# A change to a kernel

A Trainium2 kernel in raw Bass. Each change is traced through the code before it is run; then its result is given, and at the end why.

## The inputs

From the reference program:

~~~python
D_MODEL = 1024
BATCH = 1
SEQ = 512
DEPTH = 1
GDN_HEADS = 4
GDN_HEAD_DIM = 128
GDN_WIDTH = GDN_HEADS * GDN_HEAD_DIM
CONV_WIDTH = 4
CHUNK = 64
SWA_HEADS = 8
SWA_HEAD_DIM = 64
SWA_WIDTH = SWA_HEADS * SWA_HEAD_DIM
DILATED_CONFIGS = ((128, 1), (512, 4), (2048, 16))
BAND_BLOCK = 128
MIX_WIDTH = GDN_WIDTH + SWA_WIDTH
IN_SIZES = (3 * GDN_WIDTH, GDN_WIDTH, GDN_HEADS, GDN_HEADS, SWA_WIDTH, SWA_WIDTH, SWA_WIDTH)
IN_COLS = sum(IN_SIZES)
IN_SPLITS = tuple(int(c) for c in np.cumsum(IN_SIZES)[:-1])
D_FF = 2816
FFN_CONV_WIDTH = 3
RMS_EPS = 1e-6
L2_EPS = 1e-6
SSM_GROUP = 16
SSM_STATE = 64
SSM_WIDTH = D_MODEL // 2
SSM_GROUPS = SSM_WIDTH // SSM_GROUP
HEAD_DIM = 64
N_HEADS = D_MODEL // HEAD_DIM
N_KV = N_HEADS // 4
HPG = N_HEADS // N_KV
ATTN_WIDTH = N_HEADS * HEAD_DIM
KV_WIDTH = N_KV * HEAD_DIM
CMP_BLOCK = 32
CMP_STRIDE = 16
CMP_HIDDEN = 4 * HEAD_DIM
SLC_BLOCK = 64
SLC_TOPK = 16
WINDOW = 512
Q_CHUNK = 64
FORCED_SCORE = 1e4
N_GROUPS = 4
EPS = 1e-6
def setup_inputs(seed=0):
    out = dict(first_inputs(seed))
    for name, value in second_inputs(seed + 1).items():
        if name != "x":
            out[name + "_2"] = value
    return out
def setup_inputs(seed=0):
    import zlib
    import numpy as np
    out = dict(_drawn_inputs(seed))
    spreads = {}
    factors = {'ln1': 2.932,
     'gdn_norm': 5.278,
     'ln2': 3.687,
     'ada_b_2': 3.891,
     'norm1_g_2': 8.0,
     'ssm_lam_re_2': 8.0,
     'ssm_lam_im_2': 5.3,
     'ssm_log_dt_2': 5.835,
     'ssm_b_re_2': 7.019,
     'ssm_b_im_2': 7.405,
     'ssm_c_re_2': 8.0,
     'ssm_c_im_2': 7.351,
     'nsa_cmp_pos_2': 8.0,
     'norm2_g_2': 3.656,
     'moe_b_group_2': 8.0,
     'moe_b_expert_2': 8.0,
     'final_g_2': 2.786}
    for name, (base, spread) in spreads.items():
        noise = np.random.default_rng([zlib.crc32(name.encode()), seed]).standard_normal(out[name].shape)
        drawn = base * np.exp(spread * noise) if base else spread * noise
        out[name] = __import__('jax').numpy.asarray(drawn.astype(out[name].dtype))
    for name, factor in factors.items():
        out[name] = (out[name] * factor).astype(out[name].dtype)
    return out
~~~

## The kernel

This version passes the check below. Parts that the changes do not touch are left out, as marked.

~~~python
import math
from contextlib import ExitStack
import numpy as np
import concourse.bass as bass
from concourse import mybir
F32 = mybir.dt.float32
ALU = mybir.AluOpType
ACT = mybir.ActivationFunctionType
AX = mybir.AxisListType.X
NEG = -1e30
U32 = mybir.dt.uint32
F32R = mybir.dt.float32r
NSLOT = 4
NEXP = 32
NDYN = 7
NBLK = NEXP + NDYN
# ... lines 17 to 19 left out
BASE = 40612
def layout(items):
    at, n = {}, 0
    for name, *shape in items:
        w = int(np.prod(shape))
        at[name] = (n, shape)
# ... lines 26 to 64 left out
class Engine:
    def __init__(self, e, sem):
        self.e, self.sem, self.n, self.seen, self.load = e, sem, 0, {}, 0.0
    def wait(self, *toks):
        for t in toks:
            if t is None:
                continue
            if isinstance(t, list):
                self.wait(*t)
                continue
            sem, v = t
            if v > self.seen.get(sem.name, 0):
                self.e.wait_ge(sem, v)
                self.seen[sem.name] = v
    def mark(self, ins):
        ins.then_inc(self.sem, 1)
        self.n += 1
        return (self.sem, self.n)
    def last(self):
        return (self.sem, self.n) if self.n else None
    def __call__(self, fn, *toks):
        self.wait(*toks, self.last())
        return self.mark(fn(self.e))
def program(nc, I, out, dbg=None, stop=None):
# ... lines 89 to 91 left out
    with ctx:
        M = ctx.enter_context(nc.sbuf_tensor("arena", [128, BASE], F32))
        PS = ctx.enter_context(nc.psum_tensor("banks", [128, 8, 512], F32))
        V = Engine(nc.vector, sem("s_v"))
        A = Engine(nc.scalar, sem("s_a"))
        G = Engine(nc.gpsimd, sem("s_g"))
        PE = Engine(nc.tensor, sem("s_pe"))
        SY = Engine(nc.sync, sem("s_sy"))
        compute = [V, A, G, PE]
# ... lines 101 to 103 left out
        top = [0]
        ext = {"at": BASE, "tensor": None}
        upper = []
        def open_upper(name, shape, dtype):
            own = ExitStack()
            t = own.enter_context(nc.sbuf_tensor(f"{name}{len(kept)}", shape, dtype))
            kept.append(name)
            upper.append(own)
            return t
# ... lines 113 to 120 left out
        def open_plain(at):
            ext["at"] = at
            ext["tensor"] = open_upper("plain", [128, ARENA - at], F32)
# ... lines 124 to 130 left out
        def alloc(*shape):
            n = int(np.prod(shape))
            if top[0] < BASE < top[0] + n:
                top[0] = ext["at"]
            o = top[0]
            top[0] += n
            assert top[0] <= ARENA, top[0]
            return view(o, *shape)
        def view(o, *shape):
            n = int(np.prod(shape))
            if o < BASE:
                assert o + n <= BASE, (o, n)
                ap = M[:, o:o + n]
            else:
                ap = ext["tensor"][:, o - ext["at"]:o - ext["at"] + n]
            if len(shape) == 2:
                ap = ap.rearrange("p (a b) -> p a b", a=shape[0])
            elif len(shape) == 3:
                ap = ap.rearrange("p (a b c) -> p a b c", a=shape[0], b=shape[1])
            return ap
# ... lines 151 to 155 left out
        def take():
            for _ in range(8):
                b = bank_at[0]
                bank_at[0] = (b + 1) % 8
                if not bank_held[b]:
                    bank_held[b] = True
                    PE.wait(bank_free[b])
                    return b, PS[:, b, :]
            raise RuntimeError("banks")
        def give(b, *toks):
            bank_held[b] = False
            bank_free[b] = list(toks)
        ring = [view(alloc_o, SLOT) for alloc_o in range(0, NSLOT * SLOT, SLOT)]
        top[0] = NSLOT * SLOT
        ring_sem = [sem(f"s_w{i}") for i in range(NSLOT)]
        ring_n = [0] * NSLOT
        ring_free = [[] for _ in range(NSLOT)]
        ring_at = [0]
        def stream(src):
            s = next(x % NSLOT for x in range(ring_at[0], ring_at[0] + NSLOT) if ring_free[x % NSLOT] is not None)
            ring_at[0] = (s + 1) % NSLOT
            SY.wait(ring_free[s])
            ring_free[s] = None
            n = src.shape[-1]
            nc.sync.dma_start(ring[s][:, 0:n], src).then_inc(ring_sem[s], 16)
            ring_n[s] += 16
            return s, ring[s], (ring_sem[s], ring_n[s])
        def stream_rows(rows, offset, done, *toks):
            s = next(x % NSLOT for x in range(ring_at[0], ring_at[0] + NSLOT) if ring_free[x % NSLOT] is not None)
            ring_at[0] = (s + 1) % NSLOT
            G.wait(ring_free[s], *toks)
            ring_free[s] = None
            nc.gpsimd.indirect_dma_start(out=ring[s], out_offset=None, in_=rows, in_offset=offset).then_inc(done, 16)
            return s, ring[s]
        def unload(s, tok):
            ring_free[s] = [tok]
        def reserve(slots, *engines):
            for s in slots:
                for e in engines:
                    e.wait(ring_free[s])
                ring_free[s] = None
            return slots[0] * SLOT
        def give_back(slots, *toks):
            for s in slots:
                ring_free[s] = list(toks)
        dma_n = [0]
        def fetch(dst, src, *toks):
# ... lines 203 to 205 left out
            nc.scalar.dma_start(dst, src).then_inc(s, 16)
            return (s, 16)
        stores = []
        def store(dst, src, *toks):
            s = sem(f"s_o{len(stores)}")
            SY.wait(*toks)
            nc.sync.dma_start(dst, src).then_inc(s, 16)
            stores.append((s, 16))
        def fence():
            toks = [e.last() for e in compute]
            for e in compute:
                e.wait(*toks)
        def dump(name, ap, *toks):
            if dbg is not None and name in dbg:
                if len(ap.shape) == 3:
                    ap = ap.rearrange("p a b -> p (a b)")
                store(dbg[name], ap, *toks, *[e.last() for e in compute])
                for e in compute:
# ... lines 224 to 230 left out
        def evac(dst, src, *toks, scale=None, bias=None, eng=None):
            n = int(np.prod(src.shape[1:]))
            e = eng or pick(n / 0.96 + 130, n / 1.2 + 190)
            if e is A:
                if bias is not None:
                    return A(lambda e: e.activation(dst, src, ACT.Identity, bias=bias,
                                                    scale=1.0 if scale is None else scale), *toks)
                return A(lambda e: e.activation(dst, src, ACT.Copy, scale=1.0 if scale is None else scale), *toks)
            if scale is None and bias is None:
                return V(lambda e: e.tensor_copy(dst, src), *toks)
            if bias is None:
                return V(lambda e: e.tensor_scalar(dst, src, scale, None, ALU.mult), *toks)
            return V(lambda e: e.tensor_scalar(dst, src, scale, bias, ALU.mult, ALU.add), *toks)
        def group(o, pairs):
            n = len(pairs)
            for k, (l, r) in enumerate(pairs):
                ins = nc.tensor.matmul(o, l, r, start=(k == 0), stop=(k == n - 1))
            return ins
# ... lines 249 to 252 left out
        def part(base, at, name):
            o, shape = at[name]
# ... lines 255 to 260 left out
        K = {n: part(cst, CONST_AT, n) for n, *_ in CONST_ITEMS}
        C = {n: part(col, COLS_AT, n) for n, *_ in COLS_ITEMS}
# ... lines 263 to 267 left out
        ss, r4 = small[:, 0:4], small[:, 4:8]
        mod = alloc(48)
        cs = alloc(8)
        sc1 = alloc(8)
        sc2 = alloc(8)
        for e in compute:
            e.wait(t_cst, t_col)
        def rstd(r, ss, width, eps, *toks):
            n = r.shape[-1]
            m, q = rs_tmp[:, 0:n], rs_tmp[:, 16:16 + n]
            t = V(lambda e: e.tensor_scalar(m, ss, 1.0 / width, eps, ALU.mult, ALU.add), *toks)
# ... lines 279 to 284 left out
        def row_rstd(x, junk, ss, r, tx):
            tx = tx if isinstance(tx, list) and len(tx) == 4 else [tx] * 4
            for t in (0, 2, 1, 3):
                if t % 2:
                    tv = V(lambda e: e.tensor_tensor_reduce(junk[1], x[:, t, :], x[:, t, :], 1.0, 0.0, ALU.mult,
                                                            ALU.add, ss[:, t:t + 1]), tx[t])
                else:
                    ta = A(lambda e: e.activation(junk[0], x[:, t, :], ACT.Square, accum_out=ss[:, t:t + 1]), tx[t])
            return rstd(r, ss, 1024.0, 1e-6, ta, tv)
        def to_fm(src, dst, nf, tok, scale=None, bias=None, at=0):
            done = []
            for f in range(nf):
                b, p = take()
                PE.wait(tok)
                for t in range(4):
                    ins = tp(p[:, t * 128:(t + 1) * 128], src[:, t, f * 128:(f + 1) * 128])
                tt = PE.mark(ins)
                te = evac(dst[:, at + f, :], p, tt, scale=None if scale is None else scale[:, f:f + 1],
                          bias=None if bias is None else bias[:, f:f + 1])
                give(b, te)
                done.append(te)
            return done
        def to_hx(src, tok, scale, bias=None, tmps=None):
            H = parts["hx"]
            done, tl = [], {}
            for f in range(8):
                b, p = take()
                PE.wait(tok)
                for t in range(4):
# ... lines 314 to 320 stand in the diff
                    give(b, te)
                else:
                    m = tmps[f % 4]
                    te = V(lambda e: e.tensor_scalar(m, p, scale[:, f:f + 1], bias[:, f:f + 1], ALU.mult, ALU.add),
                           tt, tl.get(f - 4))
                    give(b, te)
                    th_ = A(lambda e: e.activation(hi, m, ACT.Copy), te)
                    te = (G if f % 2 else V)(lambda e: e.tensor_tensor(lo, m, hi.bitcast(F32), ALU.subtract), th_)
                    tl[f] = te
                done.append(te)
            return done
        def split(src, tok, eng):
            i = parts["at"]
            parts["at"] = (i + 1) % 4
            hi, lo = parts["u"][:, i, 0, :], parts["u"][:, i, 1, :]
            t = A(lambda e: e.activation(hi, src, ACT.Copy), tok, parts["free"][i])
            return hi, lo, eng(lambda e: e.tensor_tensor(lo, src, hi.bitcast(F32), ALU.subtract), t), i
        later = []
        def flush():
            while later:
                later.pop(0)()
        def gemm4(w, tw, act, nk, tokens, banks=None, first=True, last=True, weng=(V, V)):
            if banks is None:
                while sum(bank_held) > 4:
                    later.pop(0)()
                banks = [take() for _ in range(4)]
            read = {}
            for k in range(nk):
                wh, wl, wt, wi = split(w[:, k, :], tw, weng[k % 2])
                read[k % 2] = wt
                ah, al, at, ai = act(k)
                if k >= nk // 4:
                    for _ in range(-(-len(later) // (nk - k))):
                        later.pop(0)()
                PE.wait(at, wt)
                sh, sl_, mh, ml = (ah, al, wh, wl) if tokens else (wh, wl, ah, al)
                for i in range(4):
                    q = slice(128 * i, 128 * i + 128)
                    o = banks[i][1]
                    nc.tensor.matmul(o, sh[:, q], mh, start=first and k == 0, stop=False)
                    nc.tensor.matmul(o, sh[:, q], ml, start=False, stop=False)
                    ins = nc.tensor.matmul(o, sl_[:, q], mh, start=False, stop=last and k == nk - 1)
                t = PE.mark(ins)
                parts["free"][wi] = t
                if ai is not None:
                    parts["free"][ai] = t
            return banks, PE.last(), list(read.values())
# ... lines 368 to 370 left out
        def of_tiles(src, tok, eng=None):
            return lambda k: split(src[:, k, :], tok, eng or G)
        def hx_group(o, q, small_w):
            H = parts["hx"]
            return group(o, [(H[:, m, k, q].bitcast(F32), small_w[:, k, :]) for k in range(8) for m in range(2)])
        x_v = lambda name: I[name].rearrange("(t p) d -> p t d", p=128)
        pbase = top[0]
        yT = alloc(8, 512)
        x = view(pbase, 4, 1024)
# ... lines 380 to 384 left out
        mark1 = top[0]
        o_z = reserve([3], V, A)
# ... lines 387 to 390 left out
        tx = []
        for t in range(4):
            s_x = sem(f"s_x{t}")
            nc.sync.dma_start(x[:, t, :], x_v("x")[:, t, :]).then_inc(s_x, 16)
            tx.append((s_x, 16))
        tr = row_rstd(x, jk(cT), ss, r4, tx)
        for t in range(4):
            eng = G if t % 2 else V
            tr = [tr] if not isinstance(tr, list) else tr
            tr.append(eng(lambda e: e.tensor_scalar(x[:, t, :], x[:, t, :], r4[:, t:t + 1], None, ALU.mult), tr[0]))
        th = to_hx(x, tr, C["ln1"])
        def gemm_fm(w, tw, rhs, nk, nsub, trhs, width=512):
            for s in range(nsub):
                b, p = take()
                PE.wait(tw, trhs)
                ins = group(p, [(w[:, k, s * 128:(s + 1) * 128], rhs[:, k, :]) for k in range(nk)])
                yield s, b, p, PE.mark(ins)
        def w8(r, n=512):
            return r[:, 0:8 * n].rearrange("p (k n) -> p k n", k=8)
        def padded(dst, s, p, tm):
            for half in range(2):
                rows = slice(64 * half, 64 * half + 64)
                t = evac(dst[rows, 2 * s + half, :], p[rows, :], tm, eng=V)
            return t
        def zero_halves(dst, n):
            for half in range(2):
                rows = slice(64 - 64 * half, 128 - 64 * half)
                t = G(lambda e: e.memset(dst[rows].rearrange("p (a b) n -> p a b n", b=2)[:, :, half, :], 0.0))
# ... lines 419 to 423 left out
        def conv_qkv(f, b, p, tm):
            pd, ac = pad[f % 2], acc[f % 2]
            t = A(lambda e: e.activation(pd[:, 3:515], p, ACT.Copy), tm, tpad.get(f - 2))
# ... lines 427 to 434 left out
            tacc[f % 2] = A(lambda e: e.activation(cT[:, f, :], ac, ACT.Silu), t)
        tpad = {}
        act_h = of_hx(th)
        for c in range(3):
            sl, r, tw = stream(I["w_in"][c])
            banks, tm, ts = gemm4(w8(r), tw, act_h, 8, False)
            unload(sl, ts)
            later += [lambda f=4 * c + s, b=banks[s], tm=tm: conv_qkv(f, *b, tm) for s in range(4)]
        sl, r, tw = stream(I["w_in"][3])
        banks, tm, ts = gemm4(w8(r), tw, act_h, 8, True)
        unload(sl, ts)
        later += [lambda t=t, b=banks[t], tm=tm: give(b[0], A(lambda e: e.activation(z[:, t, :], b[1], ACT.Silu), tm))
                  for t in range(4)]
        for c in (4, 5):
            sl, r, tw = stream(I["w_in"][c])
            banks, tm, ts = gemm4(w8(r), tw, act_h, 8, False)
            unload(sl, ts)
            for s in range(4):
                if c == 4:
                    later.append(lambda s=s, b=banks[s], tm=tm: give(b[0], evac(qbT[:, s, :], b[1], tm)))
                else:
                    later.append(lambda s=s, b=banks[s], tm=tm: give(b[0], padded(kbT, s, b[1], tm)))
        sl, r, tw = stream(I["w_in"][6])
        banks, tm, ts = gemm4(w8(r), tw, act_h, 8, True)
# ... lines 459 to 482 left out
        def attention(heads, tables, scratch, finish):
            P = [view(scratch + 512 * i, 512) for i in range(4)]
            T = [view(scratch + 2048 + 512 * i, 512) for i in range(3)]
            st = view(scratch + 3584, 3, 4 * len(heads))
            nu = 4 * len(heads)
            tab, te, tT, tPV, tqk, ob, tx_ = {}, {}, {}, {}, {}, {}, {}
            for i in range(nu + 4):
                yield
                if i < nu:
# ... lines 492 to 495 left out
                    q, k, _ = heads[h]
# ... lines 497 to 509 left out
                if 0 <= j < nu:
                    n = (j % 4 + 1) * 128
                    b, p = take()
                    PE.wait(te[j])
# ... lines 514 to 520 left out
                if 0 <= j < nu:
# ... lines 522 to 525 left out
                    PE.wait(te[j])
# ... lines 527 to 532 left out
        top[0] = mark1
# ... lines 534 to 551 left out
        to_fm(yb, yT, 4, V.last(), at=4)
        fence()
        if stop == "swa":
            SY.wait(*stores)
# ... lines 556 to 559 left out
        top[0] = o_c + 6144
# ... lines 561 to 563 left out
        Y, U, O = view(o_q, 4, 512), view(o_q + 2048, 4, 512), view(o_q + 4096, 4, 512)
        KT, BT, QT, DT = alloc(4, 512), alloc(4, 512), alloc(4, 512), alloc(4, 512)
# ... lines 566 to 592 left out
        ins = nc.tensor.matmul(p[:, 16:32], K["blk"], g[:, 1, :], start=True, stop=True)
# ... lines 594 to 604 left out
        for t in range(4):
            for m, dst in enumerate((qt, kt, vt)):
# ... lines 607 to 609 left out
                tt = PE.mark(ins)
                te = evac(dst[:, t, :], p, tt, eng=V)
                give(b, te)
                if m < 2:
                    for h in range(4):
                        ta = A(lambda e: e.activation(DT[:, 0, 0:128], dst[:, t, h * 128:(h + 1) * 128], ACT.Square,
# ... lines 616 to 644 left out
        for t in range(4):
# ... lines 646 to 652 left out
            for c in range(2):
                ta = A(lambda e: e.activation(dl[:, 2 * t + c, :], pv[:, :, 64 * c + 63], ACT.Exp), tm)
# ... lines 655 to 658 left out
            ta = A(lambda e: e.activation(U[:, t, :], U[:, t, :], ACT.Exp), tv)
# ... lines 660 to 670 left out
            tv = V(lambda e: e.tensor_tensor(AT[:, t, :], p, U[:, t, :], ALU.mult), tm, tE)
            give(b, tv)
            tv = V(lambda e: e.tensor_tensor(PT[:, t, :], p2, U[:, t, :], ALU.mult), tm2)
            give(b2, tv)
            tv = V(lambda e: e.tensor_tensor(hv(XT[:, t, :]), hv(AT[:, t, :]), bc(K["m1"].unsqueeze(1), 4, 128), ALU.mult))
            tv = V(lambda e: e.tensor_tensor(hv(XT[:, t, :]), bc(ident.unsqueeze(1), 4, 128), hv(XT[:, t, :]), ALU.subtract))
# ... lines 677 to 729 left out
        S, vn = X[:, 0, :], X[:, 1, :]
        ts = V(lambda e: e.memset(S, 0.0))
        for c in range(8):
# ... lines 733 to 740 left out
            tv = V(lambda e: e.tensor_tensor(vn[rows, :], p[rows, :], U[rows, t, :], ALU.add), tm)
# ... lines 742 to 759 left out
        for t in range(4):
            for h, s in enumerate(H4):
                ta = A(lambda e: e.activation(Y[:, 0, 0:128], O[:, t, s], ACT.Square,
                                              accum_out=g[:, 1, 4 * t + h:4 * t + h + 1]))
        tr = rstd(g[:, 1, :], g[:, 1, :], 128.0, 1e-6, ta)
        for t in range(4):
            tz = G(lambda e: e.tensor_tensor(O[:, t, :], O[:, t, :], z[:, t, :], ALU.mult), ta)
            tv = V(lambda e: e.tensor_tensor(hv(O[:, t, :]), hv(O[:, t, :]), fac(1, t), ALU.mult), tz, tr)
# ... lines 768 to 776 left out
        if stop == "gdn":
            SY.wait(*stores)
# ... lines 779 to 783 left out
        def project_rows(srcT, nk, chunks, resid, *toks, scale=None):
# ... lines 785 to 789 left out
            for n in range(2):
                banks = None
                for src, k0, kn in chunks[n]:
                    sl, r, tw = stream(src)
# ... lines 794 to 799 left out
        top[0] = pbase
        act = alloc(22, 512)
        x = alloc(4, 1024)
        xs = view(pbase + 4096, 4, 1024)
        tx = fetch(x, x_v("x"), [e.last() for e in compute])
        V.wait(tx)
        project_rows(yT, 8, [[(I["w_out"][n], 0, 8)] for n in range(2)], x)
        dump("x2", x)
        def normed(x, xs, gain, bias, tmps, *toks):
            A.wait(*toks)
            V.wait(*toks)
            tr = row_rstd(x, [xs[:, 0, :], xs[:, 1, :]], ss, r4, V.last())
            done = []
            for t in range(4):
                eng = G if t % 2 else V
                done.append(eng(lambda e: e.tensor_scalar(xs[:, t, :], x[:, t, :], r4[:, t:t + 1], None, ALU.mult), tr))
            return to_hx(xs, done, gain, bias, tmps)
        th = normed(x, xs, C["ln2"], None, None)
# ... lines 818 to 827 left out
        def modulation(c):
            sl, r, tw = stream(I["ada"][c])
# ... lines 830 to 857 left out
        for c in range(11):
            sl, r, tw = stream(I["w_gu"][c])
# ... lines 860 to 871 left out
        tr = row_rstd(x, jk(act[:, 8:16, :]), ss, r4, V.last())
        for t in range(4):
            tv = V(lambda e: e.scalar_tensor_tensor(x[:, t, :], x[:, t, :], r4[:, t:t + 1], lnf, ALU.mult, ALU.mult), tr, tl)
        dump("xb", x)
        fence()
        if stop == "b1":
            SY.wait(*stores)
# ... lines 879 to 884 left out
        grow = view(o_grow, 1024)
        o_att = o_grow + 1024
        xs = view(pbase, 4, 1024)
        V(lambda e: e.scalar_tensor_tensor(sc1, mod[:, 8:16], 1.0, C["n1"], ALU.add, ALU.mult))
        tmod = V(lambda e: e.scalar_tensor_tensor(sc2, mod[:, 32:40], 1.0, C["n2"], ALU.add, ALU.mult))
        dump("mod", mod)
        def row_of(cols, dst, tmps):
            banks = [take(), take()]
            for f in range(8):
                d = tmps[f % 2]
                tv = V(lambda e: e.tensor_scalar(d, ident, cols[:, f:f + 1], None, ALU.mult), PE.last())
                PE.wait(tv)
                p = banks[f // 4][1]
                PE.mark(nc.tensor.matmul(p[:, (f % 4) * 128:(f % 4 + 1) * 128], ones, d, start=True, stop=True))
            te = []
            for n in range(2):
                te.append(evac(dst[:, n * 512:(n + 1) * 512], banks[n][1], PE.last()))
                give(banks[n][0], te[-1])
            return te
        tmps = [view(xo + 512 * i, 512) for i in range(4)]
        th = normed(x, xs, sc1, mod[:, 0:8], tmps, tmod)
# ... lines 906 to 908 left out
        top[0] = o_att
# ... lines 910 to 914 left out
        top[0] = o_grow
# ... lines 916 to 924 left out
        def project(chunk, tokens, put):
            sl, r, tw = stream(I["w_in2"][chunk])
# ... lines 927 to 933 left out
        def put_c(s, p, tm):
            dst = (kc2, vc2)[s // 2]
            t = None
            for half in range(2):
                gg_ = 2 * (s % 2) + half
                src = p[64 * half:64 * half + 64, :]
# ... lines 940 to 950 left out
        ta = A(lambda e: e.activation(gates.rearrange("p a b -> p (a b)"), p[:, 0:192], ACT.Sigmoid), PE.mark(ins))
# ... lines 952 to 964 left out
        for kv in range(2):
            sl, r, tw = stream(I["cmp_w1"][kv])
            w = r[:, :].rearrange("p (k n) -> p k n", k=16)
            src = (kc2, vc2)[kv]
            PE.wait(tw, V.last(), A.last())
            for hh in range(2):
# ... lines 971 to 979 left out
                ta = A(lambda e: e.activation(hid[:, hh, :].rearrange("p (g n) -> p g n", g=4)[:, :, 0:31],
# ... lines 981 to 985 left out
            PE.wait(ta)
# ... lines 987 to 1012 left out
        for t in range(4):
# ... lines 1014 to 1017 left out
            for par in range(2):
# ... lines 1019 to 1027 left out
                for a in range(2):
                    tv = V(lambda e: e.tensor_tensor(S5[:, a, par], p4[:, a], bc(K["cmpm"][:, t, :].unsqueeze(1), 4, 32),
# ... lines 1030 to 1032 left out
            tv = V(lambda e: e.tensor_tensor(S_, S_, bc(mx.unsqueeze(2), 16, 32), ALU.subtract))
            ta = A(lambda e: e.activation(Sf, Sf, ACT.Exp, scale=0.125), tv)
# ... lines 1035 to 1038 left out
            PE.wait(ta)
            for gi in range(4):
                ins = tp(p[:, 128 * gi:128 * gi + 128], Sf[:, 128 * gi:128 * gi + 128])
            te = evac(cpt[t % 2], p, PE.mark(ins))
            give(b, te)
            bs = [take(), take()]
            PE.wait(te)
# ... lines 1046 to 1049 left out
            for n in range(2):
                tv = V(lambda e: e.tensor_tensor(
# ... lines 1052 to 1065 left out
        def fin2(n, o, den, tok):
# ... lines 1067 to 1070 left out
            tv = V(lambda e: e.tensor_tensor(f, o, bc(rd[:, h % 2, :].unsqueeze(2), 4, 64), ALU.mult), tok, t_fin.get(n - 2))
# ... lines 1072 to 1075 left out
        def ssm():
# ... lines 1077 to 1093 left out
            ta = A(lambda e: e.activation(dt_, C["ldt"], ACT.Exp))
            yield
            tv = V(lambda e: e.tensor_tensor(a1, C["lre"], dt_, ALU.mult), ta)
            ta = A(lambda e: e.activation(mag, a1, ACT.Exp), tv)
# ... lines 1098 to 1143 left out
            for m, (s0, s1, op) in enumerate(((0, 1, ALU.subtract), (1, 0, ALU.add))):
# ... lines 1145 to 1147 left out
                tv = V(lambda e: e.tensor_tensor(b3(bbd[:, m, :]), b3(bbd[:, m, :]), tmpB, op))
# ... lines 1149 to 1153 left out
                t_bb = evac(bbT[:, m, :], p, PE.mark(ins), eng=V)
# ... lines 1155 to 1160 left out
            def tables(s):
                if s < 16:
# ... lines 1163 to 1165 left out
                    G(lambda e: e.tensor_tensor(a3d(cl), ca, cb, ALU.mult), t_v.get(s - 2), t_sin, t_bb)
                    G(lambda e: e.tensor_tensor(a3d(g1), sa, sb_, ALU.mult))
                    G(lambda e: e.tensor_tensor(cl, cl, g1, ALU.subtract))
                    yield
                    G(lambda e: e.tensor_tensor(a3d(sl_), sa, cb, ALU.mult))
                    G(lambda e: e.tensor_tensor(a3d(g1), ca, sb_, ALU.mult))
                    t_g[s] = G(lambda e: e.tensor_tensor(sl_, sl_, g1, ALU.add))
            def inputs(s):
                if s < 16:
                    oo = 32 * (s % 4)
                    pr[s] = []
                    for m in range(2):
# ... lines 1178 to 1180 left out
                        pr[s].append((b, p, PE.mark(ins)))
# ... lines 1182 to 1198 left out
            for s in range(16):
# ... lines 1200 to 1202 left out
                V(lambda e: e.tensor_tensor(vr, p0, cl, ALU.mult), t_g[s], m0, t_y.get(s - 2))
# ... lines 1204 to 1210 left out
                tv = V(lambda e: e.tensor_tensor(c2, p0, sl_, ALU.mult))
# ... lines 1212 to 1216 left out
                V(lambda e: e.tensor_tensor(vi, vi, c2, ALU.subtract))
# ... lines 1218 to 1226 left out
                tv = V(lambda e: e.tensor_tensor(vi, c2, sl_, ALU.mult))
                tg1 = G(lambda e: e.tensor_tensor(vr, vr, vi, ALU.subtract), tv)
# ... lines 1229 to 1232 left out
                tg2 = G(lambda e: e.tensor_tensor(c1, c1, c2, ALU.add), t_v[s])
# ... lines 1234 to 1241 left out
        give_back([0, 1, 2, 3], *[e.last() for e in compute])
# ... lines 1243 to 1246 left out
        tat = to_fm(att, attT, 8, [V.last(), G.last()])
        ssT = view(pbase + 2048, 4, 512)
        ta = A(lambda e: e.activation(uT.rearrange("p a b -> p (a b)"), uT.rearrange("p a b -> p (a b)"),
                                      ACT.Gelu_apprx_tanh), V.last())
# ... lines 1251 to 1253 left out
        sl, r, tw = stream(I["glu"])
        banks, tm, ts = gemm4(r[:, 0:2048].rearrange("p (k n) -> p k n", k=4), tw, of_tiles(uT, ta), 4, False)
        unload(sl, ts)
        later += [lambda s=s, b=banks[s], tm=tm: give(b[0], put_s(s, b[1], tm)) for s in range(4)]
        mT = att.rearrange("p a b -> p (a b)").rearrange("p (f n) -> p f n", f=8)
        sg = [view(xo + 512 * i, 512) for i in range(8)]
        tm1 = [view(pbase + 512 * i, 512) for i in range(4)]
# ... lines 1261 to 1263 left out
        def put_gate(s, m, p, tm):
            t_sg[s, m] = A(lambda e: e.activation(sg[4 * m + s], p, ACT.Sigmoid), tm, t_m.get((s, m)))
            return t_sg[s, m]
        def put_att(s, p, tm):
            t_m[s, 0] = V(lambda e: e.tensor_tensor(tm1[s], p, sg[s], ALU.mult), tm, t_sg[s, 0], t_m1.get(s))
            return t_m[s, 0]
        def put_ssm(c, s, p, tm):
            f = 4 * c + s
            t_m[s, 1] = V(lambda e: e.tensor_tensor(mT[:, f, :], p, sg[4 + s], ALU.mult), tm, t_sg[s, 1])
            t_m1[s] = G(lambda e: e.tensor_tensor(mT[:, f, :], mT[:, f, :], tm1[s], ALU.add), t_m[s, 1])
            return t_m[s, 1]
        for c in range(2):
            project(6 + c, False, lambda s, p, tm: put_gate(s, 0, p, tm))
            project(8 + c, False, lambda s, p, tm: put_gate(s, 1, p, tm))
            sl, r, tw = stream(I["nsa_wo"][c])
            banks, tm, ts = gemm4(w8(r), tw, of_tiles(attT, tat), 8, False)
            unload(sl, ts)
            later += [lambda s=s, b=banks[s], tm=tm: give(b[0], put_att(s, b[1], tm)) for s in range(4)]
            banks, tm, ts = gemm4(wS[:, :, 512 * c:512 * c + 512], twS, of_tiles(ssT, V.last()), 4, False)
            later += [lambda c=c, s=s, b=banks[s], tm=tm: give(b[0], put_ssm(c, s, b[1], tm)) for s in range(4)]
        unload(slS, ts)
        flush()
        x = view(xo, 4, 1024)
# ... lines 1287 to 1305 stand in the diff
        lg = alloc(4, 36)
        b, p = take()
        PE.wait(th)
        for t in range(4):
            ins = hx_group(p[:, 36 * t:36 * t + 36], slice(128 * t, 128 * t + 128), C["wr"])
        t = V(lambda e: e.tensor_tensor(lg, p[:, 0:144].rearrange("p (t n) -> p t n", t=4),
                                        bc(C["rb"].unsqueeze(1), 4, 36), ALU.add), PE.mark(ins))
        give(b, t)
# ... lines 1314 to 1320 stand in the diff
        el = alloc(4, 8)
        eg_ = alloc(4, 32)
        go = alloc(4, 4)
        ge = alloc(4, 4)
        R = lambda i: rt[:, i, :]
        def first_max(vals, n, mx, onehot, tmp_):
            io = bc(K["iota16"][:, 0:n].unsqueeze(1), 4, n)
            V(lambda e: e.tensor_reduce(mx, vals, AX, ALU.max))
            V(lambda e: e.tensor_tensor(onehot, vals, bc(mx.unsqueeze(2), 4, n), ALU.is_equal))
            V(lambda e: e.tensor_scalar(tmp_, onehot, -64.0, 64.0, ALU.mult, ALU.add))
            V(lambda e: e.tensor_tensor(tmp_, tmp_, io, ALU.add))
            V(lambda e: e.tensor_reduce(R(15), tmp_, AX, ALU.min))
            V(lambda e: e.tensor_tensor(onehot, io, bc(R(15).unsqueeze(2), 4, n), ALU.is_equal))
        first_max(lg[:, :, 0:4], 4, R(0), go, ge)
        V(lambda e: e.tensor_tensor(ge, lg[:, :, 0:4], bc(R(0).unsqueeze(2), 4, 4), ALU.subtract))
        t = A(lambda e: e.activation(ge, ge, ACT.Exp), V.last())
# ... lines 1337 to 1346 left out
        V(lambda e: e.tensor_tensor(R(4), R(3), R(2), ALU.subtract))
        t = A(lambda e: e.activation(R(4), R(4), ACT.Exp), V.last())
# ... lines 1349 to 1352 left out
        mk2 = [alloc(4, 32) for _ in range(2)]
# ... lines 1354 to 1361 left out
        tv = V(lambda e: e.tensor_tensor(mks, mk2[0], mk2[1], ALU.add))
        b, p = take()
        PE.wait(tv)
        for t in range(4):
            group(p[:, 32 * t:32 * t + 32], [(K["triS"], mks[:, t, :])] + [(ones, mks[:, u, :]) for u in range(t)])
        tm = PE.mark(group(p[:, 128:160], [(ones, mks[:, t, :]) for t in range(4)]))
        fl2 = lambda ap: ap.rearrange("p a b -> p (a b)")
        V(lambda e: e.tensor_copy(fl2(pos), p[:, 0:128]), tm)
        tv = V(lambda e: e.tensor_copy(cnt, p[:, 128:160]))
# ... lines 1371 to 1379 left out
        V(lambda e: e.tensor_tensor(ob, cum, nov, ALU.subtract))
# ... lines 1381 to 1384 left out
        V(lambda e: e.tensor_tensor(mks, bc(io32.unsqueeze(1), 4, 32), blk, ALU.subtract))
        V(lambda e: e.tensor_tensor(mks, mks, q_, ALU.mult))
        V(lambda e: e.tensor_tensor(blk, blk, mks, ALU.add))
        for k in range(2):
            for src, dst in ((blk, bk), (pos, ik)):
                V(lambda e: e.tensor_tensor(mks, mk2[k], src, ALU.mult))
                V(lambda e: e.tensor_reduce(dst[:, k, :], mks, AX, ALU.add))
        ohi = [alloc(128) for _ in range(8)]
        ohb = [alloc(2, NBLK) for _ in range(8)]
        for n in range(8):
            t, k = n // 2, n % 2
            V(lambda e: e.tensor_scalar(ohi[n], K["iota"], ik[:, k, t:t + 1], None, ALU.is_equal))
            for m in range(2):
                tv = V(lambda e: e.tensor_scalar(ohb[n][:, m, :], K["iota"][:, 0:NBLK], bk[:, k, t:t + 1],
# ... lines 1399 to 1401 left out
        tm = PE.mark(group(p[:, 0:2 * NBLK], [(ohi[n], fl2(ohb[n])) for n in range(8)]))
        tb_, td_ = alloc(2, NBLK), alloc(2, NBLK)
        idx = alloc(2, NBLK).bitcast(U32)
        V(lambda e: e.tensor_copy(fl2(tb_), p[:, 0:2 * NBLK]), tm)
        give(b, V.last())
        V(lambda e: e.tensor_scalar(td_, tb_, 0.0, SKIP, ALU.is_equal, ALU.mult))
        V(lambda e: e.scalar_tensor_tensor(td_, tb_, -1.0, td_, ALU.add, ALU.add))
        tidx = V(lambda e: e.tensor_copy(idx, td_))
        dd = alloc(2, NDYN, 32)
        ej = alloc(NDYN)
        idw = alloc(NDYN).bitcast(U32)
        jj = bc(K["iota16"][:, 0:NDYN].unsqueeze(2), NDYN, 32)
        V(lambda e: e.tensor_tensor(dd[:, 0], bc(ob.unsqueeze(1), NDYN, 32), jj, ALU.is_le))
        V(lambda e: e.tensor_tensor(dd[:, 1], bc(cum.unsqueeze(1), NDYN, 32), jj, ALU.is_gt))
        V(lambda e: e.tensor_tensor(dd[:, 0], dd[:, 0], dd[:, 1], ALU.mult))
        V(lambda e: e.tensor_tensor(dd[:, 0], dd[:, 0], bc(io32.unsqueeze(1), NDYN, 32), ALU.mult))
# ... lines 1418 to 1431 stand in the diff
        G.wait(txs, tidx, tz)
        dn_first = [e.last() for e in compute]
# ... lines 1434 to 1446 stand in the diff
                    gather(m)
                tgx = (gx_sem[i % 3], 16 * (i // 3 + 1))
# ... lines 1449 to 1461 stand in the diff
                loads[i] = (sl, r, tw, tdn)
                PE.wait(tgx)
                bs = [take(), take()]
                for f in range(8):
                    ins = tp(bs[f // 4][1][:, (f % 4) * 128:(f % 4 + 1) * 128], gx[i % 3][:, f * 128:(f + 1) * 128])
# ... lines 1467 to 1480 stand in the diff
                PE.wait(t_a[j])
# ... lines 1482 to 1516 stand in the diff
            yt = ring[t][:, 0:2048]
            ty = fetch(yt, yr[t], tall, ring_free[t], V.last())
            V(lambda e: e.tensor_scalar(yt[:, 0:1024], yt[:, 0:1024], R(5)[:, t:t + 1], None, ALU.mult), ty)
            V(lambda e: e.scalar_tensor_tensor(yt[:, 0:1024], yt[:, 1024:2048], R(6)[:, t:t + 1], yt[:, 0:1024],
                                               ALU.mult, ALU.add))
            V(lambda e: e.tensor_tensor(yt[:, 0:1024], yt[:, 0:1024], grow, ALU.mult))
            V(lambda e: e.tensor_tensor(x[:, t, :], x[:, t, :], yt[:, 0:1024], ALU.add))
        tl = fetch(grow, I["fg"], V.last())
        A.wait(V.last(), txs)
        tr = row_rstd(x, [xs[:, 0, :], xs[:, 1, :]], ss, r4, V.last())
        for t in range(4):
            tv = V(lambda e: e.scalar_tensor_tensor(x[:, t, :], x[:, t, :], r4[:, t:t + 1], grow, ALU.mult, ALU.mult), tr, tl)
            store(out[:].rearrange("(t p) d -> t p d", p=128)[t], x[:, t, :], tv)
        SY.wait(*stores)
def lay_out(w):
# ... lines 1532 to 1556 left out
    wd = f("w_down")[0].reshape(22, 128, 2, 512)
    down = np.zeros((6, 128, 4096), np.float32)
    for n in range(2):
        for i, kn in enumerate((8, 8, 6)):
            down[3 * n + i, :, 0:kn * 512] = wd[8 * i:8 * i + kn, :, n].transpose(1, 0, 2).reshape(128, -1)
# ... lines 1562 to 1590 left out
    return {
        "consts": shape_constants(),
        "cols": np.concatenate([cols[n].reshape(128, -1) for n, *_ in COLS_ITEMS], 1),
        "x": f("x")[0], "w_in": chunks(main), "w_out": chunks(f("w_out")[0]), "w_gu": chunks(gu), "w_down": down,
# ... lines 1595 to 1599 left out
def kernel(**inputs):
# ... lines 1601 to 1603 left out
    arrays, I = {}, {}
    for name, a in lay_out(inputs).items():
        a = np.ascontiguousarray(a, dtype=np.float32)
        arrays[f"in_{name}"] = a
        I[name] = nc.dram_tensor(f"in_{name}", a.shape, F32, kind="ExternalInput").ap()
    out = nc.dram_tensor("out_0", (512, 1024), F32, kind="ExternalOutput").ap()
# ... lines 1610 to 1612 left out
~~~

## The check

Each version is built for the chip and then run in the instruction-level simulator with its race detector on. The run must end, and the outputs must be finite and agree with the reference within bounds. A version can fail by a data race, a semaphore race, a deadlock, NaN or inf, wrong values, a read of memory that it has not written, or a refusal by the build. The simulator fills memory that was never written with NaN and refuses most reads of bytes that still belong to an earlier tile.

## Change 1, to the kernel above

~~~diff
--- before.py
+++ after.py
@@ -314,7 +314,11 @@
                     ins = tp(p[:, t * 128:(t + 1) * 128], src[:, t, f * 128:(f + 1) * 128])
                 tt = PE.mark(ins)
                 hi, lo = H[:, 0, f, :], H[:, 1, f, :]
-                if bias is None:
+                if scale is None:
+                    th_ = A(lambda e: e.activation(hi, p, ACT.Copy), tt)
+                    te = V(lambda e: e.tensor_tensor(lo, p, hi.bitcast(F32), ALU.subtract), th_)
+                    give(b, te)
+                elif bias is None:
                     th_ = A(lambda e: e.activation(hi, p, ACT.Copy, scale=scale[:, f:f + 1]), tt)
                     te = V(lambda e: e.scalar_tensor_tensor(lo, p, scale[:, f:f + 1], hi.bitcast(F32), ALU.mult,
                                                             ALU.subtract), th_)
@@ -1287,19 +1291,27 @@
         tx = fetch(x, xb_d.rearrange("(t p) d -> p t d", p=128), [e.last() for e in compute], (sx, 16))
         V.wait(G.last())
         dump("mT", mT)
-        tro = row_of(mod[:, 16:24], grow, [view(pbase + 128 * i, 128) for i in range(2)])
-        V.wait(tro, tx)
+        V.wait(tx)
+        rtmp = [view(pbase + 128 * i, 128) for i in range(2)]
+        gain_row, shift_row = view(o_att + 4096, 1024), view(o_att + 5120, 1024)
+        later += [lambda: V.wait(row_of(mod[:, 16:24], grow, rtmp)),
+                  lambda: V.wait(row_of(sc2, gain_row, rtmp)),
+                  lambda: V.wait(row_of(mod[:, 24:32], shift_row, rtmp))]
         project_rows(mT, 8, [[(I["w_out2"][n], 0, 8)] for n in range(2)], x, G.last(), scale=grow)
         dump("x4", x)
         fence()
-        top[0] = o_att
         xs = view(pbase, 4, 1024)
-        tmps = [view(o_att + 512 * i, 512) for i in range(4)]
-        th = normed(x, xs, sc2, mod[:, 24:32], tmps)
-        SY.wait(th, V.last(), G.last())
+        tr = row_rstd(x, [xs[:, 0, :], xs[:, 1, :]], ss, r4, V.last())
+        th = []
+        for t in range(4):
+            tv = V(lambda e: e.scalar_tensor_tensor(xs[:, t, :], x[:, t, :], r4[:, t:t + 1], gain_row, ALU.mult,
+                                                    ALU.mult), tr)
+            th.append((V, G)[t % 2](lambda e: e.tensor_tensor(xs[:, t, :], xs[:, t, :], shift_row, ALU.add), tv))
+        SY.wait(th)
         xs_sem = sem("s_xs")
         nc.sync.dma_start(xs_d.rearrange("(t p) d -> p t d", p=128), xs).then_inc(xs_sem, 16)
         txs = (xs_sem, 16)
+        th = to_hx(xs, th, None)
         top[0] = o_att + 2048
         tro = row_of(mod[:, 40:48], grow, [alloc(128), alloc(128)])
         V.wait(tro)
@@ -1314,7 +1326,6 @@
         dump("lg", lg)
         fence()
         close_upper(2)
-        open_plain(BASE)
         rt = alloc(16, 4)
         mk = alloc(4, 8)
         oh = [alloc(4, 8) for _ in range(2)]
@@ -1418,14 +1429,18 @@
         V(lambda e: e.tensor_reduce(ej, dd[:, 0], AX, ALU.add))
         V(lambda e: e.tensor_scalar(ej, ej, 128.0, K["pid"][:, 0:1], ALU.mult, ALU.add))
         tidw = V(lambda e: e.tensor_copy(idw, ej))
-        gx = [alloc(1024) for _ in range(3)]
-        xT = [alloc(8, 128) for _ in range(2)]
-        sgb = [alloc(256) for _ in range(2)]
-        aT = [alloc(2, 128) for _ in range(2)]
+        gx = [view(o_att, 1024), view(o_att + 1024, 1024), alloc(1024)]
+        sgb = [view(pbase + 3072 + 256 * i, 256) for i in range(2)]
         yo = [view(pbase + 1024 * i, 1024) for i in range(3)]
         V.wait(txs)
         A.wait(txs)
-        dnr = [alloc(2048) for _ in range(3)]
+        o3 = reserve([3], SY)
+        dnr = [view(o3, 2048), view(o3 + 2048, 2048), alloc(2048)]
+        MP = open_upper("moe_parts", [128, 11264], F32R)
+        wp = [[MP[:, 2048 * i + 1024 * m:2048 * i + 1024 * m + 1024].rearrange("p (k n) -> p k n", k=2)
+               for m in range(2)] for i in range(3)]
+        xp = [[MP[:, 6144 + 2048 * i + 1024 * m:6144 + 2048 * i + 1024 * m + 1024] for m in range(2)] for i in range(2)]
+        ap_ = [[MP[:, 10240 + 512 * i + 256 * m:10240 + 512 * i + 256 * m + 256] for m in range(2)] for i in range(2)]
         dn_sem, gx_sem, yo_sem = [[sem(f"s_{n}{i}") for i in range(3)] for n in ("dn", "gx", "yo")]
         for i in range(3):
             tz = G(lambda e: e.memset(gx[i], 0.0), [e.last() for e in compute])
@@ -1434,13 +1449,37 @@
         gu_rows = I["moe_gu"].rearrange("e p n -> (e p) n")
         dn_rows = I["moe_dn"].rearrange("e p n -> (e p) n")
         off = lambda ap: bass.IndirectOffsetOnAxis(ap=ap, axis=0)
-        t_tp, t_dn, t_gate, t_x, t_a, t_act, loads, t_up = {}, {}, {}, {}, {}, {}, {}, {}
+        t_tp, t_dn, t_x, t_a, t_act, loads, t_up, t_read, t_ap = {}, {}, {}, {}, {}, {}, {}, {}, {}
         def gather(i):
             if i < NBLK:
                 G.wait(t_tp.get(i - 3))
                 nc.gpsimd.indirect_dma_start(
                     out=gx[i % 3], out_offset=None, in_=xs_d, in_offset=off(idx[:, 1, i:i + 1]),
                     bounds_check=511, oob_is_err=False).then_inc(gx_sem[i % 3], 16)
+        wq, wfree = [], [None] * 3
+        for i in range(NBLK + 2):
+            wq += [("up", i - 1, n) for n in range(4) if 1 <= i <= NBLK]
+            wq += [("down", i - 2, n) for n in range(2) if i >= 2]
+        at, ready = [0], {}
+        def split_next():
+            if at[0] == len(wq):
+                return
+            n = at[0]
+            at[0] += 1
+            kind, j, m = wq[n]
+            sl, r, tw, tdn = loads[j]
+            src = (r if kind == "up" else dnr[j % 3])[:, 1024 * m:1024 * m + 1024]
+            hi, lo = [q.rearrange("p k n -> p (k n)") for q in wp[n % 3]]
+            t = A(lambda e: e.activation(hi, src, ACT.Copy), tw if kind == "up" else tdn, wfree[n % 3])
+            t = (V, G)[n % 2](lambda e: e.tensor_tensor(lo, src, hi.bitcast(F32), ALU.subtract), t)
+            ready[kind, j, m] = (n % 3, t)
+            t_read.setdefault((kind, j), []).append(t)
+            if (kind, m) == ("up", 3):
+                ring_free[sl] = t_read[kind, j]
+        def mm3(o, st, mv, first, last):
+            nc.tensor.matmul(o, st[0], mv[0], start=first, stop=False)
+            nc.tensor.matmul(o, st[0], mv[1], start=False, stop=False)
+            return nc.tensor.matmul(o, st[1], mv[0], start=False, stop=last)
         for i in range(NBLK + 2):
             if i < NBLK:
                 for m in ((0, 1, 2) if i == 0 else (i + 2,)):
@@ -1449,13 +1488,13 @@
                 tdn = (dn_sem[i % 3], 16 * (i // 3 + 1))
                 if i < NEXP:
                     sl, r, tw = stream(I["moe_gu"][i])
-                    SY.wait(t_dn.get(i - 3), dn_first)
+                    SY.wait(t_read.get(("down", i - 3)), dn_first)
                     nc.sync.dma_start(dnr[i % 3], I["moe_dn"][i]).then_inc(dn_sem[i % 3], 16)
                 else:
                     dyn = sem(f"s_dyn{i - NEXP}")
                     sl, r = stream_rows(gu_rows, off(idw[:, i - NEXP:i - NEXP + 1]), dyn, tidw)
                     tw = tdn = (dyn, 32)
-                    G.wait(t_dn.get(i - 3))
+                    G.wait(t_read.get(("down", i - 3)))
                     nc.gpsimd.indirect_dma_start(
                         out=dnr[i % 3], out_offset=None, in_=dn_rows,
                         in_offset=off(idw[:, i - NEXP:i - NEXP + 1])).then_inc(dyn, 16)
@@ -1467,14 +1506,12 @@
                     if f % 4 == 3:
                         PE.mark(ins)
                 t_tp[i] = PE.last()
-                done = []
-                for f in range(8):
-                    eng = V if f < 4 else A
-                    done.append(evac(xT[i % 2][:, f, :], bs[f // 4][1][:, (f % 4) * 128:(f % 4 + 1) * 128], t_tp[i],
-                                     t_up.get(i - 2), scale=sc2[:, f:f + 1], bias=mod[:, 24 + f:25 + f], eng=eng))
-                give(bs[0][0], done[3])
-                give(bs[1][0], done[7])
-                t_x[i] = [done[3], done[7]]
+                t_x[i] = []
+                for n in range(2):
+                    h, l = [q[:, 512 * n:512 * n + 512] for q in xp[i % 2]]
+                    t = A(lambda e: e.activation(h, bs[n][1], ACT.Copy), t_tp[i], t_up.get(i - 2))
+                    t_x[i].append(V(lambda e: e.tensor_tensor(l, bs[n][1], h.bitcast(F32), ALU.subtract), t))
+                    give(bs[n][0], t_x[i][-1])
             j = i - 2
             if j >= 0:
                 b, p = take()
@@ -1482,35 +1519,54 @@
                 for f in range(2):
                     ins = tp(p[:, f * 128:(f + 1) * 128], sgb[j % 2][:, f * 128:(f + 1) * 128])
                 t_act[j] = PE.mark(ins)
-                t_a[j] = evac(aT[j % 2].rearrange("p a b -> p (a b)"), p[:, 0:256], t_act[j], t_dn.get(j - 2))
-                give(b, t_a[j])
-            j = i - 1
-            if 0 <= j < NBLK:
-                sl, r, tw, _ = loads[j]
-                b, p = take()
-                PE.wait(tw, t_x[j])
-                tm = PE.mark(group(p, [(xT[j % 2][:, k, :], w8(r)[:, k, :]) for k in range(8)]))
-                t_up[j] = tm
-                unload(sl, tm)
-                ta = A(lambda e: e.activation(sgb[j % 2], p[:, 0:256], ACT.Silu), tm, t_act.get(j - 2))
-                t_a[j] = V(lambda e: e.tensor_tensor(sgb[j % 2], sgb[j % 2], p[:, 256:512], ALU.mult), ta)
-                give(b, t_a[j])
+                h, l = ap_[j % 2]
+                t = A(lambda e: e.activation(h, p[:, 0:256], ACT.Copy), t_act[j], t_dn.get(j - 2))
+                t_ap[j] = V(lambda e: e.tensor_tensor(l, p[:, 0:256], h.bitcast(F32), ALU.subtract), t)
+                give(b, t_ap[j])
+            up = 0 <= i - 1 < NBLK
+            while i == 1 and at[0] < 3:
+                split_next()
+            if up:
+                j = i - 1
+                bu, pu = take()
+                PE.wait(t_x[j])
+                for k in range(8):
+                    u, tw = ready["up", j, k // 2]
+                    PE.wait(tw)
+                    st = [q[:, 128 * k:128 * k + 128] for q in xp[j % 2]]
+                    ins = mm3(pu, st, [q[:, k % 2, :] for q in wp[u]], k == 0, k == 7)
+                    if k % 2:
+                        wfree[u] = PE.mark(ins)
+                        split_next()
+                t_up[j] = PE.last()
+            if up:
+                j = i - 1
+                ta = A(lambda e: e.activation(sgb[j % 2], pu[:, 0:256], ACT.Silu), t_up[j], t_act.get(j - 2))
+                t_a[j] = V(lambda e: e.tensor_tensor(sgb[j % 2], sgb[j % 2], pu[:, 256:512], ALU.mult), ta)
+                give(bu, t_a[j])
             j = i - 2
             if j >= 0:
-                wd = dnr[j % 3].rearrange("p (k n) -> p k n", k=2)
-                PE.wait(t_a[j], loads[j][3])
+                bs = [take(), take()]
+                PE.wait(t_ap[j])
+                for k in range(2):
+                    u, tw = ready["down", j, k]
+                    PE.wait(tw)
+                    for n in range(2):
+                        ins = mm3(bs[n][1], [q[:, 128 * k:128 * k + 128] for q in ap_[j % 2]],
+                                  [q[:, n, :] for q in wp[u]], k == 0, k == 1)
+                    wfree[u] = PE.mark(ins)
+                    split_next()
+                t_dn[j] = PE.last()
                 te = []
                 for n in range(2):
-                    b, p = take()
-                    tm = PE.mark(group(p, [(aT[j % 2][:, k, :], wd[:, k, n * 512:(n + 1) * 512]) for k in range(2)]))
-                    te.append(evac(yo[j % 3][:, n * 512:(n + 1) * 512], p, tm,
+                    te.append(evac(yo[j % 3][:, n * 512:(n + 1) * 512], bs[n][1], t_dn[j],
                                    (yo_sem[j % 3], 16 * (j // 3)) if j >= 3 else None, eng=(A, V)[n]))
-                    give(b, te[-1])
-                t_dn[j] = PE.last()
+                    give(bs[n][0], te[-1])
                 G.wait(te)
                 nc.gpsimd.indirect_dma_start(
                     out=y_d, out_offset=off(idx[:, 0, j:j + 1]), in_=yo[j % 3], in_offset=None,
                     bounds_check=1023, oob_is_err=False).then_inc(yo_sem[j % 3], 16)
+        give_back([3], *[e.last() for e in compute])
         tall = [(yo_sem[i], 16 * len(range(i, NBLK, 3))) for i in range(3)]
         yr = y_d.rearrange("(t p k) d -> t p (k d)", p=128, k=2)
         for t in range(4):
~~~

### Trace

1. Hunks in order.
   - `to_hx` gains a `scale is None` branch: A copies bank `p` to `hi`, V subtracts to `lo`.
   - Second-block tail: three `row_of` calls go into `later`, the one for `grow` moved and two new. `rtmp` is at pbase, `gain_row` and `shift_row` at o_att+4096 and +5120. Modulated `xs` is written to `xs_d`, then `to_hx(xs, th, None)`.
   - `open_plain(BASE)` goes.
   - MoE buffers move: gx[0:2] at o_att, sgb at pbase+3072, dnr[0:2] in ring slot 3, new `moe_parts` of 11264 F32R words.
   - `split_next`, `wq`, `wfree`, `ready` and `mm3` are added.
   - dnr reload waits on `t_read` instead of `t_dn`.
   - xT evacuation becomes xp split, aT becomes ap_, and up/down matmuls become triple matmuls; `give_back([3], ...)` follows.

2. `to_hx`. `th_` waits `tt`, V waits `th_`, and `give(b, te)` follows V. A and V touch bank `p` in sequence, and the next taker waits for V, so there is no bank conflict. The V operands are one PSUM and one SBUF input. H was last read before the `fence()`.

3. Deferred `row_of`. Do they finish before `grow` scales anything, and do the banks suffice? `flush()` precedes, so `later` holds 3 entries. In `gemm4` with nk=8, pops start at k=2: ceil(3/6)=1, ceil(2/5)=1, ceil(1/4)=1, so all three run at k=2,3,4. Banks held are 4+2=6 of 8. Each lambda waits V on its result before that gemm ends. The matmuls they insert use other banks, so the open groups keep their written bits.

4. `rtmp` reuse: `d = tmps[f % 2]` is written after `PE.last()`, which covers the matmul two steps back, also across calls. The old tm1 bytes there were read by G, and `V.wait(G.last())` closes that. Old readers of the rows' region that were PE operands or split sources are covered, since the evacuation waits `PE.last()` and PE waited for the splits. The allocation line of `att` (hence mT) is left out, so its distance from o_att+4096 cannot be checked.

5. Modulation of xs. A's junk in xs[0] precedes `tr`; V writes `xs[:, t, :]` after it, and t odd gives the add to G after `tv`. `gain_row` may be written by A, but `V.wait(row_of(...))` and the fence cover it. `th` holds the two V and two G tokens; both SY and PE wait on all four. The value x*r*sc2 + shift equals what the old bias path computed per feature.

6. Space. MP: 3*2048 = 6144, + 2*2048 = 10240, + 2*512 = 11264, matching the slices. In bytes it is 45056. Above the arena, about 208 KiB − 40612*4, that is about 212,800 − 162448 = about 50,350 bytes, so about 5,300 remain if `close_upper(2)` leaves nothing else there; the old `open_plain(BASE)` took ARENA−BASE at that same place. The plain allocs must now end below BASE. Moved out are gx 2048, xT 2048, sgb 512, aT 512 and dnr 4096, 9216 words; the full sum cannot be formed, as o_att and several allocs are left out.

7. Reused homes. gx[0:2] lie below top = o_att+2048, and each memset waits for every engine. sgb and yo lie in xs, and `V.wait(txs)` and `A.wait(txs)` precede writes there. Slot 3: `reserve([3], SY)` makes SY wait for its readers, and `dn_first` is waited too. The MP bytes were hx and u, last used before the fence.

8. `wq` order: up0 ×4, then up1 ×4, down0 ×2, up2 ×4, down1 ×2. At i=1, three splits: up0 0..2. k=1 splits (up0,3), k=3,5,7 split (up1,0..2); loads[1] was set earlier in this same trip. At i=2, ups split (up1,3), (down0,0), (down0,1), (up2,0), then the down loop splits (up2,1), (up2,2). Consumption matches `wq`, always three ahead, and n and n+3 share a wp slot just marked in `wfree`. Last: i=39 splits (up38,3), (down37,0), (down37,1), (down38,0), then (down38,1); afterwards `at[0] == len(wq)` returns. No missing key appears.

9. Split hazards. A writes `hi` after `wfree`, and PE had waited for the previous `lo`, hence also its read of `hi`. PE waits on the `lo` token, which follows A's write. `t_read` alternates V and G, and a list holds both, so releasing a slot waits for all reads. At trip i, `t_read[("down", i-3)]` was filled at k=3 and k=5 of trip i-1, complete before the dnr reload.

10. Ring with three slots: at `stream(i)` only load i-1 is held, because (up i-2, 3) was split in trip i-1. `next(...)` always finds a slot. Dynamic loads wait dyn ≥ 32, both DMAs. dn_sem reaches 16*(i//3+1), and its next increment is issued only after the split whose A instruction waited for the current one. That closes the semaphore race.

11. Cycles: A may stall on load i, whose SY or G issue depends on splits of earlier trips only. G issues its dynamic DMA before the splits that need it, and `G.wait(te)` follows the splits feeding those matmuls. No cycle.

12. Indices. xp column 128k equals 512*(k//4)+128*(k%4). Up weights 1024m hold k=2m, 2m+1, read as `k // 2`, `k % 2`. Down weights 1024k hold two 512 halves, read as n. Start flags are first on each bank. xp waits `t_up[i-2]`, ap_ waits `t_dn[j-2]`, sgb waits `t_act[j-2]`; all are set in earlier trips. Peak banks held are 2 or 3. The lost product lo·lo is small.

13. End: `give_back([3], ...)` gives a list, so `fetch(yt, ..., ring_free[3])` waits for the dnr readers; slots 0 to 2 carry their last `t_read` lists.

14. Every traced access closes. The riskiest new one is the reload of dnr and ring slots after splits rather than matmuls, closed by `t_read` holding both V and G tokens. Left open are the allocation sum below BASE and the place of mT relative to `gain_row`, both in lines left out. The forecast is a pass.

Verdict before the run: it passes the check (chance of passing: 77 in 100).

### Result

The version passed the check.

## Why change 1 passed

A near version failed with a data race:

~~~text
RaceCondition: Single-core race (core 0)
WRITE(moe_parts7) without proper synchronization with prior op READ(moe_parts7) which is PE instruction #6263, but this WRITE is only synchronized with PE instructions through #6260.
Prior Instruction I-16357 :  PE Matmult out=[dt.float32@banks_set+1536:[[4096, 128], [1, 512]]] in=[dt.float32r@moe_parts7_set:[[11264, 128], [1, 512]], dt.float32r@moe_parts7_set+7168:[[11264, 128], [1, 128]]] start_tensor_calc=False stop_tensor_calc=False tile_size=(128, 128) tile_position=(0, 0) 
[cut]
~~~

From that version to this one:

~~~diff
--- before.py
+++ after.py
@@ -1525,5 +1525,5 @@
                 give(b, t_ap[j])
             up = 0 <= i - 1 < NBLK
-            while ("up", i - 1, 3) not in ready and up:
+            while i == 1 and at[0] < 3:
                 split_next()
             if up:
@@ -1538,11 +1538,6 @@
                     if k % 2:
                         wfree[u] = PE.mark(ins)
+                        split_next()
                 t_up[j] = PE.last()
-            j = i - 2
-            if j >= 0:
-                while ("down", j, 1) not in ready:
-                    split_next()
-            if i < NBLK:
-                split_next()
             if up:
                 j = i - 1
@@ -1561,7 +1556,6 @@
                                   [q[:, n, :] for q in wp[u]], k == 0, k == 1)
                     wfree[u] = PE.mark(ins)
+                    split_next()
                 t_dn[j] = PE.last()
-                if i < NBLK:
-                    split_next()
                 te = []
                 for n in range(2):
~~~

The weak place is the three-slot weight buffer `wp`. An up block consumes four units, so unit 3 must reuse `wp[0]`, and its only guard is `wfree[n % 3]`, which must already hold the mark of unit 0's last matmul.

The passing version splits three units at `i == 1` (`while i == 1 and at[0] < 3`). It then calls `split_next()` only after `wfree[u] = PE.mark(ins)`, in both the up and the down loop. Unit n+3 therefore always waits for the readers of unit n.

The near version ran `while ("up", i - 1, 3) not in ready and up` before any up matmul. At i=1 unit 3 was written to `wp[0]` with `wfree[0]` still None.

The message fits this. The read's moving operand starts at offset 0 of `moe_parts7`, which is `wp[0]` hi. The stationary operand at +7168 = 6144+1024 is the lo part of `xp[0]`, column 0. This is the third matmul of `mm3` at k=0, #6263. PE #6260 is then likely the last transpose of i=1, the last PE work that A had waited for. The message does not name the writing instruction; A's hi copy of unit 3 is likely.

The deciding rule, that a slot's rewrite waits for its readers' token, comes from the code and the message. On a chip the overwritten weights would give wrong products (not run).

The trace in hindsight. The forecast was right. Step 8 decided it: three units ahead, with n+3 split just after unit n's mark. Step 9 adds the hi/lo order. Recounted, the walk holds at i=1, 2 and 39.

Step 12 is false: "Peak banks held are 2 or 3"; in the block loop each pair or single bank is given before the next take, so the peak is 2.

Step 7's "The MP bytes were hx and u" rested on left-out lines, as did the doubts in steps 4 and 6. The pass settles for the simulator that the allocations fit and that mT does not disturb `gain_row`. Step 14 ranked the `dnr` and ring reload as riskiest, while the near run shows that `wp` reuse was the tighter place.

To carry over. When split-ahead work shares a small rotating buffer, count the units issued before the first consumer's mark and check that the saved free token is the one for the slot's latest reader, not None or stale.
